# A change to a kernel

A Trainium2 kernel in Tile. Each change is traced through the code before it is run; then its result is given, and at the end why.

## The inputs

From the reference program:

~~~python
D_MODEL = 1024
BATCH = 1
SEQ = 1024
DEPTH = 1
HEAD_DIM = 64
N_Q_HEADS = 8
N_KV_HEADS = 2
WINDOW = 128
ATT_BLOCK = 128
N_BUCKETS = 32
MAX_DISTANCE = 128
REC_HEADS = 4
REC_KEY_DIM = 128
REC_VAL_DIM = 128
REC_CHUNK = 64
D_FF = 2816
PLE_DIM = 256
EPS = 1e-6
ATT_Q_W = N_Q_HEADS * HEAD_DIM
ATT_KV_W = N_KV_HEADS * HEAD_DIM
REC_K_W = REC_HEADS * REC_KEY_DIM
REC_V_W = REC_HEADS * REC_VAL_DIM
IN_W = ATT_Q_W + 2 * ATT_KV_W + 2 * REC_K_W + 2 * REC_V_W + 2 * D_MODEL
kernel_name = "hybrid_swa_hgrn2_macaron_block"
_drawn_inputs = setup_inputs
def setup_inputs(seed: int = 0) -> dict:
    key = jax.random.key(seed)
    ks = jax.random.split(key, 24)
    f32 = jnp.float32
    def nrm(k, shape, scale):
        return jax.random.normal(k, shape, f32) * scale
    def gain(k, shape):
        return 1.0 + 0.05 * jax.random.normal(k, shape, f32)
    return {
        "x": nrm(ks[0], (BATCH, SEQ, D_MODEL), 1.0),
        "p": nrm(ks[1], (DEPTH, BATCH, SEQ, PLE_DIM), 1.0),
        "rel_bias": nrm(ks[2], (N_BUCKETS, N_Q_HEADS), 0.5),
        "lb_param": nrm(ks[3], (DEPTH + 1, REC_K_W), 1.0),
        "norm_ffn1": gain(ks[4], (DEPTH, D_MODEL)),
        "w_ffn1_in": nrm(ks[5], (DEPTH, D_MODEL, 2 * D_FF), D_MODEL ** -0.5),
        "w_ffn1_out": nrm(ks[6], (DEPTH, D_FF, D_MODEL), D_FF ** -0.5),
        "norm_mix": gain(ks[7], (DEPTH, D_MODEL)),
        "w_in": nrm(ks[8], (DEPTH, D_MODEL, IN_W), D_MODEL ** -0.5),
        "attn_sinks": nrm(ks[9], (DEPTH, N_Q_HEADS), 1.0),
        "rec_norm": gain(ks[10], (DEPTH, REC_VAL_DIM)),
        "w_att_proj": nrm(ks[11], (DEPTH, ATT_Q_W, D_MODEL), ATT_Q_W ** -0.5),
        "w_rec_proj": nrm(ks[12], (DEPTH, REC_V_W, D_MODEL), REC_V_W ** -0.5),
        "w_out": nrm(ks[13], (DEPTH, D_MODEL, D_MODEL), D_MODEL ** -0.5),
        "norm_ffn2": gain(ks[14], (DEPTH, D_MODEL)),
        "w_ffn2_in": nrm(ks[15], (DEPTH, D_MODEL, 2 * D_FF), D_MODEL ** -0.5),
        "w_ffn2_out": nrm(ks[16], (DEPTH, D_FF, D_MODEL), D_FF ** -0.5),
        "norm_ple": gain(ks[17], (DEPTH, D_MODEL)),
        "w_ple_gate": nrm(ks[18], (DEPTH, D_MODEL, D_MODEL), D_MODEL ** -0.5),
        "w_ple_proj": nrm(ks[19], (DEPTH, PLE_DIM, D_MODEL), PLE_DIM ** -0.5),
        "norm_final": gain(ks[20], (D_MODEL,)),
    }
def setup_inputs(seed=0):
    import zlib
    import numpy as np
    out = dict(_drawn_inputs(seed))
    spreads = {}
    factors = {'norm_ffn1': 2.678,
     'attn_sinks': 8.0,
     'rec_norm': 3.9,
     'norm_ffn2': 3.284,
     'norm_ple': 54.312,
     'rel_bias': 3.733}
    for name, (base, spread) in spreads.items():
        noise = np.random.default_rng([zlib.crc32(name.encode()), seed]).standard_normal(out[name].shape)
        drawn = base * np.exp(spread * noise) if base else spread * noise
        out[name] = __import__('jax').numpy.asarray(drawn.astype(out[name].dtype))
    for name, factor in factors.items():
        out[name] = (out[name] * factor).astype(out[name].dtype)
    return out
~~~

## The kernel

This version passes the check below.

~~~python
from contextlib import ExitStack
import concourse.bass as bass
import concourse.tile as tile
from concourse import bass_utils, mybir
from concourse._compat import with_exitstack
F32 = mybir.dt.float32
F32R = mybir.dt.float32r
I32 = mybir.dt.int32
AF = mybir.ActivationFunctionType
ALU = mybir.AluOpType
AX = mybir.AxisListType
P = 128
T = 1024
HB = 512
D = 1024
DC = D // P
DFF = 2816
FC = DFF // P
PLE = 256
EPS = 1e-6
NEG = -1e30
ATT_SCALE = 64 ** -0.5
C_AQ, C_AK, C_AV, C_RQ, C_RF, C_RI, C_RG, C_GA, C_GB = 0, 512, 640, 768, 1280, 1792, 2304, 2816, 3840
NB = T // P
HALVES = (slice(0, HB), slice(HB, T))
R_FFN1, R_MIX, R_FFN2, R_PLE, R_FINAL, R_LB0, R_LB1, R_REC = 0, 8, 16, 24, 32, 40, 44, 48
N_ROWS = 49
@with_exitstack
def kernel_body(ctx: ExitStack, tc: tile.TileContext, x, p, rel_bias, lb_param, norm_ffn1, w_ffn1_in,
                      w_ffn1_out, norm_mix, w_in, attn_sinks, rec_norm, w_att_proj, w_rec_proj, w_out,
                      norm_ffn2, w_ffn2_in, w_ffn2_out, norm_ple, w_ple_gate, w_ple_proj, norm_final,
                      c_ident, c_onehot, c_negrow, c_levels, out):
    nc = tc.nc
    const = ctx.enter_context(tc.tile_pool(name="const", bufs=1))
    blk_pool = ctx.enter_context(tc.tile_pool(name="blk", bufs=38))
    stage = ctx.enter_context(tc.tile_pool(name="stage", bufs=3))
    scr_pool = ctx.enter_context(tc.tile_pool(name="scr", bufs=5))
    small = ctx.enter_context(tc.tile_pool(name="small", bufs=3))
    psum = ctx.enter_context(tc.tile_pool(name="psum", bufs=8, space=bass.MemoryType.PSUM))
    dram = ctx.enter_context(tc.tile_pool(name="dram", bufs=1, space=bass.MemoryType.DRAM))
    def blk(dt=F32, name="blk"):
        return blk_pool.tile([P, T], dt, name=name, tag="blk")
    def scr(name="scr"):
        return scr_pool.tile([P, HB], F32, name=name, tag="scr")
    def bank():
        return psum.tile([P, HB], F32, name="ps", tag="ps")
    def f32(t):
        return t.bitcast(F32)
    ident = const.tile([P, P], F32, name="ident")
    nc.sync.dma_start(ident, c_ident)
    levels = const.tile([P, 7 * 64], I32, name="levels")
    ones = const.tile([P, 1], F32, name="ones")
    nc.vector.memset(ones, 1.0)
    def split(src, dt_hi, dt_lo, hi_eng=None, lo_eng=None):
        (hi_eng or nc.scalar.copy)(dt_hi, src)
        (lo_eng or nc.vector).tensor_sub(dt_lo, src, f32(dt_hi))
    def load_w(src, kc):
        raw = stage.tile([P, kc * P], F32, name="wraw", tag="wraw")
        if callable(src):
            src(raw)
        else:
            nc.sync.dma_start(raw.rearrange("p (k c) -> p k c", c=P), src)
        hi = stage.tile([P, kc * P], F32R, name="whi", tag="whi")
        lo = stage.tile([P, kc * P], F32R, name="wlo", tag="wlo")
        split(raw, hi, lo)
        return hi, lo
    def passes(w, k, xhi, xlo):
        wh = w[0][:, k * P:(k + 1) * P]
        wl = w[1][:, k * P:(k + 1) * P]
        return (wh, xhi[k]), (wh, xlo[k]), (wl, xhi[k])
    side = []
    def side_step():
        if side:
            side[0][0] -= 1
            if side[0][0] == 0:
                side.pop(0)[1]()
    def gemm_steps(w, kc, xhi, xlo, ps):
        for k in range(kc):
            for n, (wk, xk) in enumerate(passes(w, k, xhi, xlo)):
                for b in range(2):
                    nc.tensor.matmul(ps[b], wk, xk[:, HALVES[b]], start=(k == 0 and n == 0),
                                     stop=(k == kc - 1 and n == 2))
            side_step()
            yield
    def gemm(src, kc, xhi, xlo):
        w = load_w(src, kc)
        ps = [bank(), bank()]
        for _ in gemm_steps(w, kc, xhi, xlo, ps):
            pass
        return ps
    def cols(w, c, n=P, k0=0, kc=DC):
        return w[k0 * P:(k0 + kc) * P, c:c + n].rearrange("(k p) c -> p k c", p=P)
    def stats(acc, n_feat, nt=NB):
        ps = bank()
        for t in range(nt):
            nc.tensor.matmul(ps[:, t:t + 1], acc[:, t * P:(t + 1) * P], ones, start=True, stop=True)
        v = small.tile([P, nt], F32, name="st_v", tag="st_v")
        nc.vector.tensor_scalar(v, ps[:, 0:nt], 1.0 / n_feat, EPS, ALU.mult, ALU.add)
        s = small.tile([P, nt], F32, name="st_s", tag="st_s")
        nc.scalar.activation(s, v, AF.Sqrt)
        r = small.tile([P, nt], F32, name="st_r", tag="st_r")
        nc.vector.reciprocal(r, s)
        for _ in range(1):
            r2 = small.tile([P, nt], F32, name="st_r2", tag="st_r2")
            nc.vector.tensor_mul(r2, r, r)
            nc.vector.tensor_mul(r2, r2, v)
            nc.vector.tensor_scalar(r2, r2, -0.5, 1.5, ALU.mult, ALU.add)
            rn = small.tile([P, nt], F32, name="st_r", tag="st_r")
            nc.vector.tensor_mul(rn, r, r2)
            r = rn
        return r
    def bcast(r, name):
        rb = blk(name=name)
        for b in range(2):
            ps = bank()
            for t in range(4):
                nc.tensor.transpose(ps[:, t * P:(t + 1) * P], r[:, 4 * b + t:4 * b + t + 1].to_broadcast([P, P]),
                                    ident)
            nc.scalar.copy(rb[:, HALVES[b]], ps)
        return rb
    R = {}
    def stats_later(acc, name):
        def first():
            R["r"] = stats(acc, D)
        def second():
            R["rstd"] = bcast(R["r"], "rstd")
        side.extend([[4, first], [3, second]])
    def add_square(acc, h, c):
        if c == 0:
            nc.scalar.activation(acc, h, AF.Square)
        else:
            for sl in HALVES:
                sq = scr("sq")
                nc.scalar.activation(sq, h[:, sl], AF.Square)
                nc.gpsimd.tensor_add(acc[:, sl], acc[:, sl], sq)
    def prep(h, gcol, name):
        hi = blk(F32R, name + "h")
        lo = blk(F32R, name + "l")
        for sl in HALVES:
            nc.scalar.activation(hi[:, sl], h[:, sl], AF.Copy, scale=gcol)
            nc.vector.scalar_tensor_tensor(lo[:, sl], h[:, sl], gcol, f32(hi)[:, sl], ALU.mult, ALU.subtract)
        return hi, lo
    rows = const.tile([64, P], F32, name="rows")
    nc.sync.dma_start(rows[R_FFN1:R_FFN1 + DC, :], norm_ffn1.rearrange("o (c q) -> (o c) q", q=P))
    xcol = []
    for c in range(DC):
        r = blk(name="xcol")
        for b in range(2):
            nc.sync.dma_start(r[:, HALVES[b]].rearrange("p (t q) -> p t q", q=P),
                              x[0, HALVES[b], c * P:(c + 1) * P].rearrange("(t p) q -> p t q", p=P))
        xcol.append(r)
    for r0, src in ((R_MIX, norm_mix), (R_FFN2, norm_ffn2), (R_PLE, norm_ple)):
        nc.scalar.dma_start(rows[r0:r0 + DC, :], src.rearrange("o (c q) -> (o c) q", q=P))
    nc.scalar.dma_start(rows[R_FINAL:R_FINAL + DC, :], norm_final.rearrange("(c q) -> c q", q=P))
    nc.scalar.dma_start(rows[R_LB0:R_LB0 + 8, :], lb_param.rearrange("l (c q) -> (l c) q", q=P))
    nc.scalar.dma_start(rows[R_REC:R_REC + 1, :], rec_norm)
    pcol = const.tile([P, N_ROWS], F32, name="pcol")
    def gain(r, c):
        return pcol[:, r + c:r + c + 1]
    ps = bank()
    nc.tensor.transpose(ps[:, 0:DC], rows[0:DC, :], ident[0:DC, 0:DC])
    nc.vector.tensor_copy(pcol[:, 0:DC], ps[:, 0:DC])
    hT = []
    acc = blk(name="acc")
    xg = []
    for c in range(DC):
        h = blk(name="hT")
        hi = blk(F32R, "xgh")
        lo = blk(F32R, "xgl")
        for b, sl in enumerate(HALVES):
            ps = bank()
            for t in range(4):
                nc.tensor.transpose(ps[:, t * P:(t + 1) * P], xcol[c][:, (4 * b + t) * P:(4 * b + t + 1) * P], ident)
            nc.scalar.activation(hi[:, sl], ps, AF.Copy, scale=gain(R_FFN1, c))
            nc.vector.scalar_tensor_tensor(lo[:, sl], ps, gain(R_FFN1, c), f32(hi)[:, sl], ALU.mult, ALU.subtract)
            (nc.vector.tensor_copy if b else nc.scalar.copy)(h[:, sl], ps)
        hT.append(h)
        xg.append((hi, lo))
    def first_stats():
        for c in range(DC):
            add_square(acc, hT[c], c)
    def first_acc():
        R["r"] = stats(acc, D)
    def first_rstd():
        R["rstd"] = bcast(R["r"], "rstd")
    side.extend([[6, first_stats], [9, first_acc], [1, first_rstd]])
    def small_params():
        ps = bank()
        nc.tensor.transpose(ps[:, 0:N_ROWS], rows[0:N_ROWS, :], ident[0:N_ROWS, 0:N_ROWS])
        nc.vector.tensor_copy(pcol[:, DC:], ps[:, DC:N_ROWS])
    sinks = const.tile([P, 8], F32, name="sinks")
    lb = const.tile([P, 4], F32, name="lb")
    lb1 = const.tile([P, 4], F32, name="lb1")
    reld = dram.tile([8, P * 384], F32, name="reld")
    def parameters():
        small_params()
        nc.scalar.dma_start(levels, c_levels)
        rel_t = const.tile([32, 8], F32, name="rel_t")
        nc.scalar.dma_start(rel_t, rel_bias)
        onehot = blk(name="onehot")
        nc.scalar.dma_start(onehot[0:32, 0:384], c_onehot)
        nc.scalar.dma_start(onehot[0:8, 384:768], c_negrow)
        nc.scalar.dma_start(sinks, attn_sinks.to_broadcast([P, 8]))
        ps = bank()
        nc.tensor.matmul(ps[0:8, 0:384], rel_t, onehot[0:32, 0:384], start=True, stop=True)
        relrow = small.tile([8, 384], F32, name="relrow", bufs=1)
        nc.vector.tensor_add(relrow, ps[0:8, 0:384], onehot[0:8, 384:768])
        nc.scalar.dma_start(reld.rearrange("h (r k) -> h r k", k=384),
                            relrow.rearrange("h (o k) -> h o k", o=1).to_broadcast([8, P, 384]))
        lbm = small.tile([P, 4], F32, name="lbm", bufs=1)
        nc.vector.tensor_max(lbm, pcol[:, R_LB0:R_LB0 + 4], pcol[:, R_LB1:R_LB1 + 4])
        lbe = small.tile([P, 2, 4], F32, name="lbe", bufs=1)
        for j, r in enumerate((R_LB0, R_LB1)):
            nc.vector.tensor_sub(lbe[:, j, :], pcol[:, r:r + 4], lbm)
        nc.scalar.activation(lbe, lbe, AF.Exp)
        lbs = small.tile([P, 4], F32, name="lbs", bufs=1)
        nc.vector.tensor_add(lbs, lbe[:, 0, :], lbe[:, 1, :])
        nc.vector.reciprocal(lbs, lbs)
        nc.vector.tensor_mul(lb, lbe[:, 0, :], lbs)
        nc.vector.tensor_scalar(lb1, lb, -1.0, 1.0, ALU.mult, ALU.add)
    side.append([20, parameters])
    GROUPS = (6, 6, 5, 5)
    def swiglu(hT, xg, w_up, w_down, next_row, after):
        xhi = [a for a, _ in xg]
        xlo = [a for _, a in xg]
        f0 = 0
        nxt = []
        acc = None
        for gi, gn in enumerate(GROUPS):
            ghi, glo = [], []
            for f in range(f0, f0 + gn):
                wg = load_w(cols(w_up, f * P), DC)
                wu = load_w(cols(w_up, DFF + f * P), DC)
                pg, pu = [bank(), bank()], [bank(), bank()]
                sg = gemm_steps(wg, DC, xhi, xlo, pg)
                su = gemm_steps(wu, DC, xhi, xlo, pu)
                if f == 0:
                    for _ in zip(sg, su):
                        pass
                for _ in sg:
                    pass
                for _ in su:
                    pass
                gh, gl = blk(F32R, "gh"), blk(F32R, "gl")
                for b, sl in enumerate(HALVES):
                    a = scr("a")
                    nc.vector.tensor_mul(a, pg[b], R["rstd"][:, sl])
                    nc.scalar.activation(a, a, AF.Silu)
                    u = scr("u")
                    nc.vector.tensor_mul(u, pu[b], R["rstd"][:, sl])
                    nc.gpsimd.tensor_mul(a, a, u)
                    nc.scalar.copy(gh[:, sl], a)
                    nc.vector.tensor_sub(gl[:, sl], a, f32(gh)[:, sl])
                ghi.append(gh)
                glo.append(gl)
            last = gi == len(GROUPS) - 1
            for c in range(DC):
                ps = gemm(cols(w_down, c * P, P, f0, gn), gn, ghi, glo)
                for b, sl in enumerate(HALVES):
                    nc.vector.scalar_tensor_tensor(hT[c][:, sl], ps[b], 0.5, hT[c][:, sl], ALU.mult, ALU.add)
                if last:
                    if acc is None:
                        acc = blk(name="acc")
                    nxt.append(prep(hT[c], gain(next_row, c), "xg"))
                    add_square(acc, hT[c], c)
                    after(c)
            f0 += gn
        return nxt, acc
    hspill = dram.tile([DC, P, T], F32, name="hspill")
    def spill(c):
        nc.sync.dma_start(hspill[c], hT[c])
    xg, acc = swiglu(hT, xg, w_ffn1_in[0], w_ffn1_out[0], R_MIX, spill)
    stats_later(acc, "mix")
    W = w_in[0]
    xhi = [a for a, _ in xg]
    xlo = [a for _, a in xg]
    tasks = {}
    queue = []
    def proj_task(src, name):
        w = load_w(src, DC)
        ps = [bank(), bank()]
        yield from gemm_steps(w, DC, xhi, xlo, ps)
        o = blk(name=name)
        for b, sl in enumerate(HALVES):
            nc.vector.tensor_mul(o[:, sl], ps[b], R["rstd"][:, sl])
        tasks[name] = o
    def gate_task(j, c):
        w = load_w(cols(W, (C_GA, C_GB)[j] + c * P), DC)
        ps = [bank(), bank()]
        yield from gemm_steps(w, DC, xhi, xlo, ps)
        for b, sl in enumerate(HALVES):
            o = scr("gl")
            nc.vector.tensor_mul(o, ps[b], R["rstd"][:, sl])
            nc.sync.dma_start(gspill[j, c, :, sl], o)
    def pump(n):
        while n and queue:
            try:
                next(queue[0])
                n -= 1
            except StopIteration:
                queue.pop(0)
    def need(name):
        while name not in tasks:
            pump(1)
        return tasks.pop(name)
    def to_tok(src, name):
        o = blk(name=name)
        for b in range(2):
            ps = bank()
            for t in range(4):
                c = 4 * b + t
                nc.tensor.transpose(ps[:, t * P:(t + 1) * P], src[:, c * P:(c + 1) * P], ident)
            nc.scalar.copy(o[:, HALVES[b]], ps)
        return o
    def load_aq(i):
        def load(raw):
            rv = raw.rearrange("p (k j c) -> p k j c", j=2, c=64)
            for j in range(2):
                nc.sync.dma_start(rv[:, :, j, :], cols(W, C_AQ + (4 * j + i) * 64, 64))
        return load
    gspill = dram.tile([2, DC, P, T], F32, name="gspill")
    gates = [gate_task(j, c) for c in range(DC) for j in range(2)]
    def head_tasks(hh):
        return [proj_task(cols(W, c0 + hh * P), f"{n}{hh}")
                for n, c0 in (("ri", C_RI), ("rf", C_RF), ("rq", C_RQ), ("rg", C_RG))]
    queue += [proj_task(cols(W, C_AV), "av"), proj_task(load_aq(0), "aq0"), proj_task(cols(W, C_AK), "ak")]
    queue += [proj_task(load_aq(i), f"aq{i}") for i in range(1, 4)]
    queue += head_tasks(0) + gates[:6]
    for hh in range(1, 4):
        queue += head_tasks(hh)
    queue += gates[6:]
    bias = [blk(name="bias") for _ in range(2)]
    for j in range(2):
        src = bass.AP(reld.tensor, reld.offset + j * 4 * P * 384 + 127, [[383, P], [P * 384, 4], [1, 256]])
        nc.scalar.dma_start(bias[j].rearrange("p (h k) -> p h k", k=256), src)
    avT = need("av")
    aq = {0: need("aq0")}
    av = to_tok(avT, "av")
    ak = need("ak")
    def attention(i, u, q, dst):
        n0 = 2 * u
        s = blk(name="s")
        sv = s.rearrange("p (j n k) -> p j n k", j=2, n=2)
        for j in range(2):
            ps = bank()
            rows_ = slice(64 * j, 64 * j + 64)
            for m in range(2):
                n = n0 + m
                k0 = max(n - 1, 0) * P
                k1 = (n + 1) * P
                off = m * 256 + 256 - (k1 - k0)
                nc.tensor.matmul(ps[:, off:(m + 1) * 256], q[rows_, n * P:(n + 1) * P], ak[rows_, k0:k1],
                                 start=True, stop=True)
            bj = bias[j][:, i * 256:(i + 1) * 256]
            pv = ps.rearrange("p (n k) -> p n k", n=2)
            if n0 == 0:
                nc.vector.memset(sv[:, j, 0, 0:P], NEG)
                nc.vector.scalar_tensor_tensor(sv[:, j, 0, P:], pv[:, 0, P:], ATT_SCALE, bj[:, P:],
                                               ALU.mult, ALU.add)
                nc.vector.scalar_tensor_tensor(sv[:, j, 1, :], pv[:, 1, :], ATT_SCALE, bj, ALU.mult, ALU.add)
            else:
                nc.vector.scalar_tensor_tensor(
                    sv[:, j], pv, ATT_SCALE, bj.rearrange("p (o k) -> p o k", o=1).to_broadcast([P, 2, 256]),
                    ALU.mult, ALU.add)
        sink = sinks[:, i:i + 5:4].rearrange("p (j o) -> p j o", o=1).to_broadcast([P, 2, 2])
        m4 = small.tile([P, 2, 2], F32, name="m4", tag="m4")
        nc.vector.tensor_reduce(m4, sv, AX.X, ALU.max)
        nc.vector.tensor_max(m4, m4, sink)
        d4 = small.tile([P, 2, 2], F32, name="d4", tag="d4")
        nc.vector.tensor_sub(d4, sink, m4)
        nm4 = small.tile([P, 2, 2], F32, name="nm4", tag="nm4")
        nc.vector.tensor_scalar_mul(nm4, m4, -1.0)
        den = small.tile([P, 2, 2], F32, name="den", tag="den")
        for j in range(2):
            for m in range(2):
                nc.scalar.activation(sv[:, j, m, :], sv[:, j, m, :], AF.Exp, bias=nm4[:, j, m:m + 1],
                                     accum_out=den[:, j, m:m + 1])
        nc.scalar.activation(d4, d4, AF.Exp)
        nc.vector.tensor_add(den, den, d4)
        nc.vector.reciprocal(den, den)
        nc.vector.tensor_tensor(
            out=s.rearrange("p (a k) -> p a k", k=256), in0=s.rearrange("p (a k) -> p a k", k=256),
            in1=den.rearrange("p j (n o) -> p (j n) o", o=1).to_broadcast([P, 4, 256]), op=ALU.mult)
        yield
        sts = []
        for j in range(2):
            pt = bank()
            for a in range(4):
                if n0 == 0 and a == 0:
                    continue
                nc.tensor.transpose(pt[:, a * P:(a + 1) * P], s[:, (4 * j + a) * P:(4 * j + a + 1) * P], ident)
            a0 = P if n0 == 0 else 0
            st = scr("pT")
            nc.scalar.copy(st[:, a0:], pt[:, a0:])
            sts.append(st)
        yield
        po = bank()
        for j in range(2):
            st = sts[j]
            for m in range(2):
                n = n0 + m
                ks = [kb for kb in range(2) if n - 1 + kb >= 0]
                for kb in ks:
                    nc.tensor.matmul(po[64 * j:64 * j + 64, m * P:(m + 1) * P],
                                     av[:, (n - 1 + kb) * P + 64 * j:(n - 1 + kb) * P + 64 * j + 64],
                                     st[:, (2 * m + kb) * P:(2 * m + kb + 1) * P],
                                     start=(kb == ks[0]), stop=(kb == 1))
        nc.scalar.copy(dst[:, n0 * P:(n0 + 2) * P], po[:, 0:2 * P])
    def split_blk(src, name):
        hi, lo = blk(F32R, name + "h"), blk(F32R, name + "l")
        for sl in HALVES:
            split(src[:, sl], hi[:, sl], lo[:, sl])
        return hi, lo
    atts = []
    units = []
    outs = []
    for step in range(16 + 2):
        if step < 16:
            i, u = divmod(step, 4)
            if u == 0:
                q = aq.pop(0) if i == 0 else need(f"aq{i}")
                o = blk(name="att")
                outs.append(o)
            units.append(attention(i, u, q, o))
            next(units[step])
            pump(2)
        if 1 <= step <= 16:
            next(units[step - 1])
            pump(2)
        if step >= 2:
            next(units[step - 2], None)
            pump(2)
            if step % 4 == 1:
                atts.append(split_blk(outs[(step - 2) // 4], "as"))
    def pairs(ap, b):
        v = ap.rearrange("p (n x b) -> p n x b", x=2, b=b)
        return v[:, :, 0, :], v[:, :, 1, :]
    def hgrn(hh):
        vT = need(f"ri{hh}")
        f = need(f"rf{hh}")
        q = need(f"rq{hh}")
        rg = need(f"rg{hh}")
        k = blk(name="rk")
        for sl in HALVES:
            nc.scalar.activation(f[:, sl], f[:, sl], AF.Sigmoid)
            nc.vector.tensor_scalar(f[:, sl], f[:, sl], lb1[:, hh:hh + 1], lb[:, hh:hh + 1], ALU.mult, ALU.add)
            nc.vector.tensor_scalar(k[:, sl], f[:, sl], -1.0, 1.0, ALU.mult, ALU.add)
        nc.scalar.activation(rg, rg, AF.Sigmoid)
        yield
        vtok = to_tok(vT, "ri")
        yield
        at = blk(name="at")
        for b in range(2):
            ps = bank()
            for t in range(4):
                cs = slice((4 * b + t) * P, (4 * b + t + 1) * P)
                nc.tensor.matmul(ps[:, t * P:(t + 1) * P], k[:, cs], q[:, cs], start=True, stop=True)
            nc.vector.tensor_tensor(
                out=at[:, HALVES[b]].rearrange("p (c t) -> p c t", t=P), in0=ps.rearrange("p (c t) -> p c t", t=P),
                in1=ident.rearrange("p (o t) -> p o t", o=1).to_broadcast([P, 4, P]), op=ALU.mult)
        yield
        nc.gpsimd.tensor_mul(q, q, f)
        yield
        qs, ks, fl = q, k, f
        for lv in range(7):
            b = 1 << lv
            nb = 64 // b
            ps = bank()
            qu = qs.rearrange("p (c n x b) -> p c n x b", c=NB, x=2, b=b)[:, :, :, 1, :]
            for c in range(NB):
                nc.tensor.matmul(ps[:, c * 64:(c + 1) * 64], ks[:, c * P:(c + 1) * P], qu[:, c],
                                 start=True, stop=True)
            nc.vector.copy_predicated(
                at.rearrange("p (c n x b) -> p c n x b", c=NB, x=2, b=b)[:, :, :, 1, :],
                levels[:, lv * 64:(lv + 1) * 64].rearrange("p (o n b) -> p o n b", o=1, b=b)
                .to_broadcast([P, NB, nb, b]),
                ps.rearrange("p (c n b) -> p c n b", c=NB, b=b))
            n = T // b // 2
            fv = fl[:, 0:2 * n].rearrange("p (n x) -> p n x", x=2)
            fL, fU = fv[:, :, 0:1], fv[:, :, 1:2]
            kl, _ = pairs(ks, b)
            _, qu2 = pairs(qs, b)
            nc.gpsimd.tensor_tensor(out=qu2, in0=qu2, in1=fL.to_broadcast([P, n, b]), op=ALU.mult)
            nc.vector.tensor_tensor(out=kl, in0=kl, in1=fU.to_broadcast([P, n, b]), op=ALU.mult)
            fn = scr("F")
            nc.vector.tensor_tensor(out=fn[:, 0:n].rearrange("p (n x) -> p n x", x=1), in0=fL, in1=fU, op=ALU.mult)
            fl = fn
            yield
        kt = to_tok(ks, "kst")
        yield
        S = blk(name="S")
        dps = [bank(), bank()]
        for c in range(NB - 1):
            cs = slice(c * P, (c + 1) * P)
            d = dps[c // 4][:, (c % 4) * P:(c % 4 + 1) * P]
            nc.tensor.matmul(d, kt[:, cs], vtok[:, cs], start=True, stop=True)
            nx = S[:, (c + 1) * P:(c + 2) * P]
            if c == 0:
                nc.vector.tensor_copy(nx, d)
            else:
                nc.vector.scalar_tensor_tensor(nx, S[:, cs], fl[:, c:c + 1], d, ALU.mult, ALU.add)
        yield
        yield
        o = blk(name="rec")
        for b in range(2):
            ps = bank()
            for t in range(4):
                c = 4 * b + t
                cs = slice(c * P, (c + 1) * P)
                nc.tensor.matmul(ps[:, t * P:(t + 1) * P], vtok[:, cs], at[:, cs], start=True, stop=(c == 0))
                if c:
                    nc.tensor.matmul(ps[:, t * P:(t + 1) * P], S[:, cs], qs[:, cs], start=False, stop=True)
            nc.scalar.copy(o[:, HALVES[b]], ps)
        sq = blk(name="rsq")
        nc.scalar.activation(sq, o, AF.Square)
        yield
        r = stats(sq, P)
        yield
        rr = bcast(r, "rrstd")
        nc.gpsimd.tensor_mul(rg, rg, rr)
        nc.vector.scalar_tensor_tensor(o, o, gain(R_REC, 0), rg, ALU.mult, ALU.mult)
        recs.append(o)
    recs = []
    for hh in range(4):
        for _ in hgrn(hh):
            pump(2)
    recs = [split_blk(a, "rs") for a in recs]
    while queue:
        pump(1)
    def load_att_proj(c):
        def load(raw):
            for j in range(2):
                nc.sync.dma_start(
                    raw[64 * j:64 * j + 64, :].rearrange("p (k c) -> p k c", c=P),
                    w_att_proj[0, 256 * j:256 * j + 256, c * P:(c + 1) * P].rearrange("(k p) c -> p k c", p=64))
        return load
    def load_gates(c):
        g = []
        for j in range(2):
            t = blk(name="gate")
            nc.sync.dma_start(t, gspill[j, c])
            nc.scalar.activation(t, t, AF.Sigmoid)
            g.append(t)
        return g
    ms = []
    gts = {0: load_gates(0)}
    for c in range(DC):
        if c + 1 < DC:
            gts[c + 1] = load_gates(c + 1)
        ga, gb = gts.pop(c)
        pa = gemm(load_att_proj(c), 4, [a for a, _ in atts], [a for _, a in atts])
        pb = gemm(cols(w_rec_proj[0], c * P, P, 0, 4), 4, [a for a, _ in recs], [a for _, a in recs])
        mh, ml = blk(F32R, "mh"), blk(F32R, "ml")
        for b, sl in enumerate(HALVES):
            nc.vector.tensor_mul(ga[:, sl], pa[b], ga[:, sl])
            nc.vector.tensor_mul(gb[:, sl], pb[b], gb[:, sl])
            nc.gpsimd.tensor_add(ga[:, sl], ga[:, sl], gb[:, sl])
            split(ga[:, sl], mh[:, sl], ml[:, sl])
        ms.append((mh, ml))
    acc = blk(name="acc")
    xg = []
    for c in range(DC):
        h = blk(name="hT")
        nc.sync.dma_start(h, hspill[c])
        ps = gemm(cols(w_out[0], c * P), DC, [a for a, _ in ms], [a for _, a in ms])
        for b, sl in enumerate(HALVES):
            nc.vector.tensor_add(h[:, sl], ps[b], h[:, sl])
        xg.append(prep(h, gain(R_FFN2, c), "xg"))
        add_square(acc, h, c)
        nc.sync.dma_start(hspill[c], h)
    stats_later(acc, "f2")
    hT = []
    for c in range(DC):
        h = blk(name="hT")
        nc.sync.dma_start(h, hspill[c])
        hT.append(h)
    xg, acc = swiglu(hT, xg, w_ffn2_in[0], w_ffn2_out[0], R_PLE, lambda c: None)
    stats_later(acc, "ple")
    prow = [blk(name="prow") for _ in range(2)]
    for c in range(2):
        nc.sync.dma_start(prow[c].rearrange("p (t q) -> p t q", q=P),
                          p[0, 0, :, c * P:(c + 1) * P].rearrange("(t p) q -> p t q", p=P))
    pt = []
    orow = {}
    def embed():
        for j in range(2):
            ph, pl = blk(F32R, "ph"), blk(F32R, "pl")
            for b, sl in enumerate(HALVES):
                ps = bank()
                for t in range(4):
                    nc.tensor.transpose(ps[:, t * P:(t + 1) * P],
                                        prow[j][:, (4 * b + t) * P:(4 * b + t + 1) * P], ident)
                split(ps, ph[:, sl], pl[:, sl])
            pt.append((ph, pl))
    def product(src, kc, xs, sl):
        w = load_w(src, kc)
        ps = bank()[:, 0:sl.stop - sl.start]
        for k in range(kc):
            for n, (wk, xk) in enumerate(passes(w, k, [a for a, _ in xs], [a for _, a in xs])):
                nc.tensor.matmul(ps, wk, xk[:, sl], start=(k == 0 and n == 0), stop=(k == kc - 1 and n == 2))
            side_step()
        return ps
    def turn(c, t0, n, hg):
        ps = bank()
        for t in range(n):
            nc.tensor.transpose(ps[:, t * P:(t + 1) * P], hg[:, t * P:(t + 1) * P], ident)
            (nc.scalar.copy if t % 2 else nc.vector.tensor_copy)(
                orow[t0 + t][:, c * P:(c + 1) * P], ps[:, t * P:(t + 1) * P])
    def final(t0, n, acc):
        r = stats(acc, D, n)
        for t in range(n):
            o = orow.pop(t0 + t)
            if t % 2:
                nc.scalar.activation(o, o, AF.Copy, scale=r[:, t:t + 1])
            else:
                nc.vector.tensor_scalar_mul(o, o, r[:, t:t + 1])
            nc.sync.dma_start(out[0, (t0 + t) * P:(t0 + t + 1) * P, :], o)
    turns, finals = [], []
    for g0, gn in ((0, 4), (4, 2), (6, 2)):
        sl = slice(g0 * P, (g0 + gn) * P)
        width = gn * P
        acc = scr_pool.tile([P, HB], F32, name="facc", tag="facc", bufs=2)[:, 0:width]
        for c in range(DC):
            pg = product(cols(w_ple_gate[0], c * P), DC, xg, sl)
            if not pt:
                embed()
            if turns:
                turn(*turns.pop(0))
            if c == 1 and finals:
                final(*finals.pop(0))
            if c == 0:
                for t in range(gn):
                    orow[g0 + t] = blk(name="orow")
            pp = product(cols(w_ple_proj[0], c * P, P, 0, 2), 2, pt, sl)
            h = hT[c][:, sl]
            g = scr("g")[:, 0:width]
            nc.vector.tensor_mul(g, pg, R["rstd"][:, sl])
            nc.scalar.activation(g, g, AF.Sigmoid)
            nc.vector.tensor_mul(g, pp, g)
            nc.vector.tensor_add(h, h, g)
            hg = scr("hg")[:, 0:width]
            nc.gpsimd.tensor_scalar_mul(hg, h, gain(R_FINAL, c))
            if c == 0:
                nc.scalar.activation(acc, h, AF.Square)
            else:
                sq = scr("sq")[:, 0:width]
                nc.scalar.activation(sq, h, AF.Square)
                nc.vector.tensor_add(acc, acc, sq)
            turns.append((c, g0, gn, hg))
        finals.append((g0, gn, acc))
    turn(*turns.pop(0))
    final(*finals.pop(0))
_INS = ['x', 'p', 'rel_bias', 'lb_param', 'norm_ffn1', 'w_ffn1_in', 'w_ffn1_out', 'norm_mix', 'w_in',
        'attn_sinks', 'rec_norm', 'w_att_proj', 'w_rec_proj', 'w_out', 'norm_ffn2', 'w_ffn2_in', 'w_ffn2_out',
        'norm_ple', 'w_ple_gate', 'w_ple_proj', 'norm_final']
def _constants():
    import numpy as np
    ident = np.eye(P, dtype=np.float32)
    dist = 255 - np.arange(384)
    n = np.maximum(dist, 0)
    large = 16 + (np.log(np.maximum(n, 1) / 16) / np.log(128 / 16) * 16).astype(np.int32)
    bucket = np.where(n < 16, n, np.minimum(large, 31))
    valid = (dist >= 0) & (dist < 128)
    onehot = ((np.arange(32)[:, None] == bucket[None, :]) & valid[None, :]).astype(np.float32)
    negrow = np.broadcast_to(np.where(valid, 0.0, NEG).astype(np.float32), (8, 384))
    lev = np.zeros((P, 7, 64), np.int32)
    s = np.arange(P)
    for lv in range(7):
        b = 1 << lv
        u = np.arange(P).reshape(-1, 2, b)[:, 1, :].reshape(-1)
        lev[:, lv, :] = ((s[:, None] // (2 * b)) == (u[None, :] // (2 * b))) & ((s[:, None] // b) % 2 == 0)
    return [("ident", ident), ("onehot", onehot), ("negrow", negrow), ("levels", lev.reshape(P, 7 * 64))]
def kernel(**inputs):
    import numpy as _np
    import concourse.bacc as _bacc
    import concourse.tile as _tile
    from concourse import mybir as _mybir
    from concourse.bass_utils import run_bass_kernel_spmd as _run
    nc = _bacc.Bacc("TRN2", target_bir_lowering=False, num_devices=1)
    arrays, args = {}, []
    for name, a in [(n, inputs[n]) for n in _INS] + _constants():
        a = _np.ascontiguousarray(a)
        arrays[f"in_{name}_dram"] = a
        args.append(nc.dram_tensor(f"in_{name}_dram", a.shape, _mybir.dt.from_np(a.dtype),
                                   kind="ExternalInput").ap())
    args.append(nc.dram_tensor("out_0_dram", (1, T, D), F32, kind="ExternalOutput").ap())
    with _tile.TileContext(nc) as tc:
        kernel_body(tc, *args)
    r = _run(nc, [arrays], core_ids=[0])
    return r.results[0]["out_0_dram"]
~~~

## The check

Each version is built for the chip and then run in the instruction-level simulator with its race detector on. The run must end, and the outputs must be finite and agree with the reference within bounds. A version can fail by a data race, a semaphore race, a deadlock, NaN or inf, wrong values, a read of memory that it has not written, or a refusal by the build. The simulator fills memory that was never written with NaN and refuses most reads of bytes that still belong to an earlier tile. Tile gives a tile its slot at its first write; tiles of one tag take their slots in the order in which the code first writes them, while other ready work may be reordered; a deadlock over slots is found when the kernel is built. The race detector takes semaphore waits and drains, with what follows from them, as order. Queue order serves between TensorE's matmuls and transposes, except in the row-tile case below; on another engine it does not order a compute instruction's write after an earlier compute instruction's read, whatever the distance. It also counts as data races, when nothing orders them, two engines on one PSUM bank and 32-partition quadrant, reads included; two matmuls from different row tiles of one tiling mode into one bank and quadrant; and two Pool instructions in which different Q7 cores both read or both write the same 16 partitions, the cores being counted from each operand's start partition. A wait on an engine's compute instruction covers its earlier compute instructions. Most reads of SBUF or PSUM bytes last written under another tensor's name are refused, padding included.

## Change 1, to the kernel above

~~~diff
--- before.py
+++ after.py
@@ -49,17 +49,22 @@
     ident = const.tile([P, P], F32, name="ident")
     nc.sync.dma_start(ident, c_ident)
     levels = const.tile([P, 7 * 64], I32, name="levels")
-    ones = const.tile([P, 1], F32, name="ones")
-    nc.vector.memset(ones, 1.0)
+    warm = const.tile([P, 1], F32, name="warm")
+    nc.vector.memset(warm, 0.0)
+    nc.scalar.activation(warm, warm, AF.Silu)
     def split(src, dt_hi, dt_lo, hi_eng=None, lo_eng=None):
         (hi_eng or nc.scalar.copy)(dt_hi, src)
         (lo_eng or nc.vector).tensor_sub(dt_lo, src, f32(dt_hi))
-    def load_w(src, kc):
+    def load_raw(src, kc):
         raw = stage.tile([P, kc * P], F32, name="wraw", tag="wraw")
         if callable(src):
             src(raw)
         else:
             nc.sync.dma_start(raw.rearrange("p (k c) -> p k c", c=P), src)
+        return raw
+    def load_w(src, kc):
+        return split_w(load_raw(src, kc), kc)
+    def split_w(raw, kc):
         hi = stage.tile([P, kc * P], F32R, name="whi", tag="whi")
         lo = stage.tile([P, kc * P], F32R, name="wlo", tag="wlo")
         split(raw, hi, lo)
@@ -91,11 +96,15 @@
     def cols(w, c, n=P, k0=0, kc=DC):
         return w[k0 * P:(k0 + kc) * P, c:c + n].rearrange("(k p) c -> p k c", p=P)
     def stats(acc, n_feat, nt=NB):
-        ps = bank()
-        for t in range(nt):
-            nc.tensor.matmul(ps[:, t:t + 1], acc[:, t * P:(t + 1) * P], ones, start=True, stop=True)
         v = small.tile([P, nt], F32, name="st_v", tag="st_v")
-        nc.vector.tensor_scalar(v, ps[:, 0:nt], 1.0 / n_feat, EPS, ALU.mult, ALU.add)
+        for t0 in range(0, nt, 4):
+            n = min(4, nt - t0)
+            ps = bank()
+            for t in range(n):
+                nc.tensor.transpose(ps[:, t * P:(t + 1) * P], acc[:, (t0 + t) * P:(t0 + t + 1) * P], ident)
+            nc.vector.tensor_reduce(v[:, t0:t0 + n], ps[:, 0:n * P].rearrange("p (t q) -> p t q", q=P), AX.X,
+                                    ALU.add)
+        nc.vector.tensor_scalar(v, v, 1.0 / n_feat, EPS, ALU.mult, ALU.add)
         s = small.tile([P, nt], F32, name="st_s", tag="st_s")
         nc.scalar.activation(s, v, AF.Sqrt)
         r = small.tile([P, nt], F32, name="st_r", tag="st_r")
@@ -124,6 +133,7 @@
             R["r"] = stats(acc, D)
         def second():
             R["rstd"] = bcast(R["r"], "rstd")
+        R.pop("rstd", None)
         side.extend([[4, first], [3, second]])
     def add_square(acc, h, c):
         if c == 0:
@@ -142,18 +152,31 @@
         return hi, lo
     rows = const.tile([64, P], F32, name="rows")
     nc.sync.dma_start(rows[R_FFN1:R_FFN1 + DC, :], norm_ffn1.rearrange("o (c q) -> (o c) q", q=P))
-    xcol = []
-    for c in range(DC):
+    def load_x(c):
         r = blk(name="xcol")
         for b in range(2):
             nc.sync.dma_start(r[:, HALVES[b]].rearrange("p (t q) -> p t q", q=P),
                               x[0, HALVES[b], c * P:(c + 1) * P].rearrange("(t p) q -> p t q", p=P))
-        xcol.append(r)
+        return r
+    W1 = w_ffn1_in[0]
+    xcol, raws = [], []
+    for c in range(DC):
+        xcol.append(load_x(c))
+        if c in (1, 3):
+            raws.append(load_raw(cols(W1, DFF * len(raws)), DC))
     for r0, src in ((R_MIX, norm_mix), (R_FFN2, norm_ffn2), (R_PLE, norm_ple)):
-        nc.scalar.dma_start(rows[r0:r0 + DC, :], src.rearrange("o (c q) -> (o c) q", q=P))
-    nc.scalar.dma_start(rows[R_FINAL:R_FINAL + DC, :], norm_final.rearrange("(c q) -> c q", q=P))
-    nc.scalar.dma_start(rows[R_LB0:R_LB0 + 8, :], lb_param.rearrange("l (c q) -> (l c) q", q=P))
-    nc.scalar.dma_start(rows[R_REC:R_REC + 1, :], rec_norm)
+        nc.sync.dma_start(rows[r0:r0 + DC, :], src.rearrange("o (c q) -> (o c) q", q=P))
+    nc.sync.dma_start(rows[R_FINAL:R_FINAL + DC, :], norm_final.rearrange("(c q) -> c q", q=P))
+    nc.sync.dma_start(rows[R_LB0:R_LB0 + 8, :], lb_param.rearrange("l (c q) -> (l c) q", q=P))
+    nc.sync.dma_start(rows[R_REC:R_REC + 1, :], rec_norm)
+    nc.sync.dma_start(levels, c_levels)
+    rel_t = const.tile([32, 8], F32, name="rel_t")
+    nc.sync.dma_start(rel_t, rel_bias)
+    onehot = blk(name="onehot")
+    nc.sync.dma_start(onehot[0:32, 0:384], c_onehot)
+    nc.sync.dma_start(onehot[0:8, 384:768], c_negrow)
+    sinks = const.tile([P, 8], F32, name="sinks")
+    nc.sync.dma_start(sinks, attn_sinks.to_broadcast([P, 8]))
     pcol = const.tile([P, N_ROWS], F32, name="pcol")
     def gain(r, c):
         return pcol[:, r + c:r + c + 1]
@@ -163,6 +186,7 @@
     hT = []
     acc = blk(name="acc")
     xg = []
+    firsts = []
     for c in range(DC):
         h = blk(name="hT")
         hi = blk(F32R, "xgh")
@@ -176,36 +200,36 @@
             (nc.vector.tensor_copy if b else nc.scalar.copy)(h[:, sl], ps)
         hT.append(h)
         xg.append((hi, lo))
+        if c in (1, 3):
+            firsts.append(split_w(raws.pop(0), DC))
     def first_stats():
         for c in range(DC):
-            add_square(acc, hT[c], c)
+            for b, sl in enumerate(HALVES):
+                if c == 0:
+                    nc.scalar.activation(acc[:, sl], hT[c][:, sl], AF.Square)
+                else:
+                    sq = scr("sq")
+                    nc.scalar.activation(sq, hT[c][:, sl], AF.Square)
+                    (nc.vector if b else nc.gpsimd).tensor_add(acc[:, sl], acc[:, sl], sq)
     def first_acc():
         R["r"] = stats(acc, D)
     def first_rstd():
         R["rstd"] = bcast(R["r"], "rstd")
-    side.extend([[6, first_stats], [9, first_acc], [1, first_rstd]])
+    side.extend([[4, first_stats], [18, first_acc], [3, first_rstd]])
     def small_params():
         ps = bank()
         nc.tensor.transpose(ps[:, 0:N_ROWS], rows[0:N_ROWS, :], ident[0:N_ROWS, 0:N_ROWS])
         nc.vector.tensor_copy(pcol[:, DC:], ps[:, DC:N_ROWS])
-    sinks = const.tile([P, 8], F32, name="sinks")
     lb = const.tile([P, 4], F32, name="lb")
     lb1 = const.tile([P, 4], F32, name="lb1")
     reld = dram.tile([8, P * 384], F32, name="reld")
     def parameters():
         small_params()
-        nc.scalar.dma_start(levels, c_levels)
-        rel_t = const.tile([32, 8], F32, name="rel_t")
-        nc.scalar.dma_start(rel_t, rel_bias)
-        onehot = blk(name="onehot")
-        nc.scalar.dma_start(onehot[0:32, 0:384], c_onehot)
-        nc.scalar.dma_start(onehot[0:8, 384:768], c_negrow)
-        nc.scalar.dma_start(sinks, attn_sinks.to_broadcast([P, 8]))
         ps = bank()
         nc.tensor.matmul(ps[0:8, 0:384], rel_t, onehot[0:32, 0:384], start=True, stop=True)
         relrow = small.tile([8, 384], F32, name="relrow", bufs=1)
         nc.vector.tensor_add(relrow, ps[0:8, 0:384], onehot[0:8, 384:768])
-        nc.scalar.dma_start(reld.rearrange("h (r k) -> h r k", k=384),
+        nc.sync.dma_start(reld.rearrange("h (r k) -> h r k", k=384),
                             relrow.rearrange("h (o k) -> h o k", o=1).to_broadcast([8, P, 384]))
         lbm = small.tile([P, 4], F32, name="lbm", bufs=1)
         nc.vector.tensor_max(lbm, pcol[:, R_LB0:R_LB0 + 4], pcol[:, R_LB1:R_LB1 + 4])
@@ -218,8 +242,23 @@
         nc.vector.reciprocal(lbs, lbs)
         nc.vector.tensor_mul(lb, lbe[:, 0, :], lbs)
         nc.vector.tensor_scalar(lb1, lb, -1.0, 1.0, ALU.mult, ALU.add)
-    side.append([20, parameters])
+    side.append([30, parameters])
     GROUPS = (6, 6, 5, 5)
+    def activate(waiting, ghi, glo):
+        while waiting:
+            pg, pu = waiting.pop(0)
+            gh, gl = blk(F32R, "gh"), blk(F32R, "gl")
+            for b, sl in enumerate(HALVES):
+                a = scr("a")
+                nc.vector.tensor_mul(a, pg[b], R["rstd"][:, sl])
+                nc.scalar.activation(a, a, AF.Silu)
+                u = scr("u")
+                nc.vector.tensor_mul(u, pu[b], R["rstd"][:, sl])
+                nc.gpsimd.tensor_mul(a, a, u)
+                nc.scalar.copy(gh[:, sl], a)
+                nc.vector.tensor_sub(gl[:, sl], a, f32(gh)[:, sl])
+            ghi.append(gh)
+            glo.append(gl)
     def swiglu(hT, xg, w_up, w_down, next_row, after):
         xhi = [a for a, _ in xg]
         xlo = [a for _, a in xg]
@@ -227,32 +266,26 @@
         nxt = []
         acc = None
         for gi, gn in enumerate(GROUPS):
-            ghi, glo = [], []
+            ghi, glo, waiting = [], [], []
             for f in range(f0, f0 + gn):
-                wg = load_w(cols(w_up, f * P), DC)
-                wu = load_w(cols(w_up, DFF + f * P), DC)
+                if firsts:
+                    wg, wu = firsts.pop(0), firsts.pop(0)
+                else:
+                    wg = load_w(cols(w_up, f * P), DC)
+                    wu = load_w(cols(w_up, DFF + f * P), DC)
                 pg, pu = [bank(), bank()], [bank(), bank()]
                 sg = gemm_steps(wg, DC, xhi, xlo, pg)
                 su = gemm_steps(wu, DC, xhi, xlo, pu)
-                if f == 0:
+                if side:
                     for _ in zip(sg, su):
                         pass
                 for _ in sg:
                     pass
                 for _ in su:
                     pass
-                gh, gl = blk(F32R, "gh"), blk(F32R, "gl")
-                for b, sl in enumerate(HALVES):
-                    a = scr("a")
-                    nc.vector.tensor_mul(a, pg[b], R["rstd"][:, sl])
-                    nc.scalar.activation(a, a, AF.Silu)
-                    u = scr("u")
-                    nc.vector.tensor_mul(u, pu[b], R["rstd"][:, sl])
-                    nc.gpsimd.tensor_mul(a, a, u)
-                    nc.scalar.copy(gh[:, sl], a)
-                    nc.vector.tensor_sub(gl[:, sl], a, f32(gh)[:, sl])
-                ghi.append(gh)
-                glo.append(gl)
+                waiting.append((pg, pu))
+                if "rstd" in R:
+                    activate(waiting, ghi, glo)
             last = gi == len(GROUPS) - 1
             for c in range(DC):
                 ps = gemm(cols(w_down, c * P, P, f0, gn), gn, ghi, glo)
@@ -332,7 +365,7 @@
     bias = [blk(name="bias") for _ in range(2)]
     for j in range(2):
         src = bass.AP(reld.tensor, reld.offset + j * 4 * P * 384 + 127, [[383, P], [P * 384, 4], [1, 256]])
-        nc.scalar.dma_start(bias[j].rearrange("p (h k) -> p h k", k=256), src)
+        nc.sync.dma_start(bias[j].rearrange("p (h k) -> p h k", k=256), src)
     avT = need("av")
     aq = {0: need("aq0")}
     av = to_tok(avT, "av")
@@ -592,8 +625,7 @@
                                         prow[j][:, (4 * b + t) * P:(4 * b + t + 1) * P], ident)
                 split(ps, ph[:, sl], pl[:, sl])
             pt.append((ph, pl))
-    def product(src, kc, xs, sl):
-        w = load_w(src, kc)
+    def product(w, kc, xs, sl):
         ps = bank()[:, 0:sl.stop - sl.start]
         for k in range(kc):
             for n, (wk, xk) in enumerate(passes(w, k, [a for a, _ in xs], [a for _, a in xs])):
@@ -610,46 +642,60 @@
         r = stats(acc, D, n)
         for t in range(n):
             o = orow.pop(t0 + t)
-            if t % 2:
-                nc.scalar.activation(o, o, AF.Copy, scale=r[:, t:t + 1])
-            else:
-                nc.vector.tensor_scalar_mul(o, o, r[:, t:t + 1])
-            nc.sync.dma_start(out[0, (t0 + t) * P:(t0 + t + 1) * P, :], o)
+            nc.scalar.activation(o[:, HALVES[0]], o[:, HALVES[0]], AF.Copy, scale=r[:, t:t + 1])
+            nc.vector.tensor_scalar_mul(o[:, HALVES[1]], o[:, HALVES[1]], r[:, t:t + 1])
+            for sl in HALVES:
+                nc.sync.dma_start(out[0, (t0 + t) * P:(t0 + t + 1) * P, sl], o[:, sl])
     turns, finals = [], []
-    for g0, gn in ((0, 4), (4, 2), (6, 2)):
-        sl = slice(g0 * P, (g0 + gn) * P)
-        width = gn * P
-        acc = scr_pool.tile([P, HB], F32, name="facc", tag="facc", bufs=2)[:, 0:width]
-        for c in range(DC):
-            pg = product(cols(w_ple_gate[0], c * P), DC, xg, sl)
-            if not pt:
-                embed()
-            if turns:
-                turn(*turns.pop(0))
-            if c == 1 and finals:
-                final(*finals.pop(0))
-            if c == 0:
-                for t in range(gn):
-                    orow[g0 + t] = blk(name="orow")
-            pp = product(cols(w_ple_proj[0], c * P, P, 0, 2), 2, pt, sl)
-            h = hT[c][:, sl]
-            g = scr("g")[:, 0:width]
-            nc.vector.tensor_mul(g, pg, R["rstd"][:, sl])
-            nc.scalar.activation(g, g, AF.Sigmoid)
-            nc.vector.tensor_mul(g, pp, g)
-            nc.vector.tensor_add(h, h, g)
-            hg = scr("hg")[:, 0:width]
+    def gate_chunk(c, t0, n, acc, wg, wp):
+        sl = slice(t0 * P, (t0 + n) * P)
+        width = n * P
+        pg = product(wg, DC, xg, sl)
+        if not pt:
+            embed()
+        while turns:
+            turn(*turns.pop(0))
+        pp = product(wp, 2, pt, sl)
+        while finals and finals[0][3] <= 0:
+            final(*finals.pop(0)[:3])
+        for f in finals:
+            f[3] -= 1
+        h = hT[c][:, sl]
+        g = scr("g")[:, 0:width]
+        nc.vector.tensor_mul(g, pg, R["rstd"][:, sl])
+        nc.scalar.activation(g, g, AF.Sigmoid)
+        nc.vector.tensor_mul(g, pp, g)
+        nc.vector.tensor_add(h, h, g)
+        hg = scr("hg")[:, 0:width]
+        if c == DC - 1:
+            nc.vector.tensor_scalar_mul(hg, h, gain(R_FINAL, c))
+        else:
             nc.gpsimd.tensor_scalar_mul(hg, h, gain(R_FINAL, c))
-            if c == 0:
-                nc.scalar.activation(acc, h, AF.Square)
-            else:
-                sq = scr("sq")[:, 0:width]
-                nc.scalar.activation(sq, h, AF.Square)
-                nc.vector.tensor_add(acc, acc, sq)
-            turns.append((c, g0, gn, hg))
-        finals.append((g0, gn, acc))
-    turn(*turns.pop(0))
-    final(*finals.pop(0))
+        if c == 0:
+            for t in range(n):
+                orow[t0 + t] = blk(name="orow")
+            nc.scalar.activation(acc, h, AF.Square)
+        else:
+            sq = scr("sq")[:, 0:width]
+            nc.scalar.activation(sq, h, AF.Square)
+            nc.vector.tensor_add(acc, acc, sq)
+        turns.append((c, t0, n, hg))
+        if c == DC - 1:
+            finals.append([t0, n, acc, 0])
+    for parts in ([(0, 4, 0)], [(4, 2, 0), (6, 2, 1)]):
+        fa = scr_pool.tile([P, HB], F32, name="facc", tag="facc", bufs=2)
+        accs = [fa[:, (t0 % 4) * P:(t0 % 4 + n) * P] for t0, n, _ in parts]
+        ws = {}
+        for c in range(DC + parts[-1][2]):
+            if c < DC:
+                ws[c] = (load_w(cols(w_ple_gate[0], c * P), DC), load_w(cols(w_ple_proj[0], c * P, P, 0, 2), 2))
+            for (t0, n, lag), acc in zip(parts, accs):
+                if 0 <= c - lag < DC:
+                    gate_chunk(c - lag, t0, n, acc, *ws[c - lag])
+    while turns:
+        turn(*turns.pop(0))
+    for f in finals:
+        final(*f[:3])
 _INS = ['x', 'p', 'rel_bias', 'lb_param', 'norm_ffn1', 'w_ffn1_in', 'w_ffn1_out', 'norm_mix', 'w_in',
         'attn_sinks', 'rec_norm', 'w_att_proj', 'w_rec_proj', 'w_out', 'norm_ffn2', 'w_ffn2_in', 'w_ffn2_out',
         'norm_ple', 'w_ple_gate', 'w_ple_proj', 'norm_final']
~~~

### Trace

1. Hunks, in order.
- `ones` is dropped; `warm` is added and Silu is run on it in place.
- `load_w` is split into `load_raw` (tag `wraw`, 3 slots) and `split_w` (tags `whi`, `wlo`, 3 slots each).
- `stats` now takes transposes into a bank for each group of four and reduces on Vector, in place of matmuls with `ones`.
- `stats_later` pops `R["rstd"]`.
- `load_x`, early `raws` and parameter DMAs move to the sync queue; `onehot`, `rel_t` and `sinks` move earlier.
- `firsts` holds two split weights.
- `first_stats` is split by half; the side counters become 4, 18, 3, then 30.
- `activate` with a `waiting` list replaces the inline gating; zip runs while `side` is non-empty.
- The bias DMAs move to sync.
- The tail becomes `gate_chunk` with `ws`, `lag` and `finals` counters.

2. `warm`. `nc.vector.memset(warm, 0.0)` writes [P,1] before the Silu reads it. Tile orders Vector to Scalar. Every former reader of `ones` was in `stats`, and those matmuls are gone. Nothing is left undefined.

3. `stats`. With nt=8, t0=0 and 4: each `ps` gets four 128-column transposes, 512 fp32, one bank. `tensor_reduce` views [P,4,128] and sums over q, writing `v[:, 0:4]` then `v[:, 4:8]`. Before, column t held the sum over the 128 feature partitions of `acc` for each token; the transposed block summed along its free axis gives the same quantity. With n=2 only `ps[:, 0:256]` is written and read. The `v` tile is written in full before the in-place `tensor_scalar`. One PSUM input per Vector instruction is legal. The cost is that `stats(acc, D)` now needs two banks, against one before.

4. Early loads. `raws` at c=1 is `cols(W1, 0)`, at c=3 `cols(W1, 2816)`: the gate and up columns of f=0. Two of three `wraw` slots are held, and `firsts` takes two of three `whi`/`wlo` slots. For f=1, `load_w` takes the third slot for `wg`, and `wu` takes the slot that f=0's `wg` leaves once its matmuls end; those are traced earlier and need nothing later. Block slots: 8 `xcol`, 1 `onehot`, 1 `acc`, 24 for `h`, `hi`, `lo`: 34 of 38. No starvation there. `rows` is fully written to row 48 before `small_params` transposes it.

5. `R.pop("rstd", None)` in `stats_later`. After the first swiglu the side list is [4, 3], so `rstd` is set at step 7 of the `av` task, whose `gemm_steps` has 8 steps; the multiply by `R["rstd"]` follows. In the tail, the first `product` has 8 `side_step` calls, also reaching 7 before `gate_chunk` reads it. Name lookups are sound.

6. The side counters against the banks. In the old code 6+9+1=16 put the whole chain within f=0, whose gemms took 4 banks, leaving 4. New: `[[4, first_stats], [18, first_acc], [3, first_rstd]]`. Where does `first_acc` fall?
 - f=0: `zip(sg, su)` gives 8 steps of `sg` and 8 of `su`, so 16 side steps. Step 4 runs `first_stats`; 12 more leave the counter of `first_acc` at 6.
 - After f=0, `waiting.append((pg, pu))`; `"rstd" in R` is false, as `R` began empty, so nothing reads those four banks.
 - f=1: `pg, pu = [bank(), bank()], [bank(), bank()]`. Side is still non-empty, so zip alternates: step 17 is `sg` k=0 (first write of `pg[0]`, `pg[1]`), step 18 is `su` k=0 (first write of `pu[0]`, `pu[1]`). All 8 slots of tag `ps` are now owned.
 - Steps 19 to 21 follow; at step 22, `su` k=2, `first_acc` runs `stats(acc, D)`, whose `ps = bank()` asks for a ninth bank.

7. Can a slot come free for it? The pool is `bufs=8`, each tile [P,512] fp32, that is 2 KiB, one bank; the Trainium skill gives 8 banks per partition, so there are no others. The holders are f=0's four and f=1's four; earlier banks from the transposes are already drained. A tile is released after all its accessors. For f=0 the accessors include `nc.vector.tensor_mul(a, pg[b], R["rstd"][:, sl])`, traced only by `activate` at the end of f=1. Its second operand is the tile from `bcast(R["r"], "rstd")`, which reads `r`, which comes from `v`, which is reduced out of the very bank that is being asked for. f=1's banks are read by the same `activate` with the same `rstd`. So the ninth bank waits for a release that waits for the ninth bank.

8. Could reordering dissolve this? Tiles of one tag are first written in code order, so f=1's four banks take slots ahead of the stats bank whatever other work moves. The cycle has no timing in it: bank, transpose, reduce, `rstd`, evacuation, bank. It closes on every schedule.

9. The tail, with the same question on weights. In the second `parts`, `ws[c]` holds two `whi`/`wlo` tiles and part (6, 2, 1) lags by one. At c=1, `ws[0]` holds two slots, the gate weight of `ws[1]` takes the third, and its projection weight needs a fourth of three. The slot of `ws[0]`'s gate frees after `gate_chunk(0, 6, ...)`, traced after `gate_chunk(1, 4, ...)`, whose `pp = product(wp, 2, pt, sl)` uses the unsplit projection weight. The bank of that `pp` must be first written before the bank of the later `pg`, so the later `pg` cannot overtake it. This is a second circular wait, independent of the first.

10. Remaining tail. `accs` are disjoint columns 0:256 and 256:512 of `fa`. `orow` is created at c=0 and `turn` for that chunk comes in a later call, so the lookup is sound. `final` splits each row by halves on Scalar and Vector and stores both halves. For (0,4) the turn of c=7 is drained by the `while turns` in the next `gate_chunk`, ahead of `final`. Values look right if they could be reached.

11. Weighing. The arithmetic, operands and names hold. Two slot cycles do not: the PSUM one in the first swiglu, met first, with 8 banks held by products that need `rstd` while `stats` needs a ninth; and the `whi`/`wlo` one in the tail. Both are properties of the traced order, so the forecast is a deadlock found while the kernel is built, before any value is computed.

Verdict before the run: it deadlocks (chance of passing: 3 in 100).

### Result

The version deadlocked.

~~~text
DeadlockException: Deadlock detected!
Tile ps_491 (needed by I-492, InstMatmult from kernel.py::104) is waiting for a slot of tag 'ps' (without tag= or offset=, a tile's tag is its name) of pool 'psum' (bufs=8); all of that tag's slots are held by ps_294, ps_295, ps_296, ps_297, ps_450, ps_451, ps_452, ps_453.
Tile whi_761 (needed by I-763, InstTensorCopy from kernel.py::56) is waiting for a slot of tag 'whi' (without tag= or offset=, a tile's tag is its name) of pool 'stage' (bufs=3); all of that tag's slots are held by whi_625, whi_631, whi_755.
Tile wraw_1032 (needed by I-1033, InstDMACopy from kernel.py::63) is waiting for a slot of tag 'wraw' (without tag= or offset=, a tile's tag is its name) of pool 'stage' (bufs=3); all of that tag's slots are held by wraw_759, wraw_902, wraw_908.
If the tiles on a line above must be live at the same time, raise bufs= for their tag or give some of them another tag.
  line 733, in kernel: with _tile.TileContext(nc) as tc:
~~~

## Trying a fix

Steps 6 and 7 found it: `ps_491` is the `stats` bank, `ps_294` to `ps_297` belong to f=0, `ps_450` to `ps_453` to f=1. The `whi_761` and `wraw_1032` waits are backlog. A repair can place both callbacks before f=1's `pu`; step 9's tail cycle needs mending too.

~~~diff
--- before.py
+++ after.py
@@ -216,5 +216,5 @@
     def first_rstd():
         R["rstd"] = bcast(R["r"], "rstd")
-    side.extend([[4, first_stats], [18, first_acc], [3, first_rstd]])
+    side.extend([[4, first_stats], [18, first_acc], [2, first_rstd]])
     def small_params():
         ps = bank()
@@ -277,5 +277,5 @@
                 sg = gemm_steps(wg, DC, xhi, xlo, pg)
                 su = gemm_steps(wu, DC, xhi, xlo, pu)
-                if side:
+                if side and not waiting:
                     for _ in zip(sg, su):
                         pass
@@ -648,5 +648,6 @@
                 nc.sync.dma_start(out[0, (t0 + t) * P:(t0 + t + 1) * P, sl], o[:, sl])
     turns, finals = [], []
-    def gate_chunk(c, t0, n, acc, wg, wp):
+    def gate_chunk(c, t0, n, acc, wg):
+        wp = load_w(cols(w_ple_proj[0], c * P, P, 0, 2), 2)
         sl = slice(t0 * P, (t0 + n) * P)
         width = n * P
@@ -689,8 +690,8 @@
         for c in range(DC + parts[-1][2]):
             if c < DC:
-                ws[c] = (load_w(cols(w_ple_gate[0], c * P), DC), load_w(cols(w_ple_proj[0], c * P, P, 0, 2), 2))
+                ws[c] = load_w(cols(w_ple_gate[0], c * P), DC)
             for (t0, n, lag), acc in zip(parts, accs):
                 if 0 <= c - lag < DC:
-                    gate_chunk(c - lag, t0, n, acc, *ws[c - lag])
+                    gate_chunk(c - lag, t0, n, acc, ws[c - lag])
     while turns:
         turn(*turns.pop(0))
~~~

In f=1, `sg` now runs alone over side steps 17 to 24; `stats` at 22 and `bcast` at 24 find two banks outside the six held, and `pu` is written afterwards. In the tail, two gate weights and one projection weight fill three slots, and each release is traced before the next need. No space is added. The risk is block slots: group 0 can reach exactly 38 with `onehot`. A further hidden fault is possible but less likely than a pass. Chance of passing: 86 in 100.

The patched version passed the check.

The run confirms that the patched version builds and computes the right values; it was not run on a chip. The patch cures the PSUM cycle. It gives up the alternation of gate and up products in f=1, and in the second pass it loads each projection weight twice. The tail hunks were not run alone, so no run proves their need. Counters that bring both callbacks due within f=0's 16 steps were another place.

## Why change 1 failed

Tiles of one tag take slots in the order in which the code first writes them, so a tile that the holders' last readers depend on must be written before the slots run out. The order comes from the check's terms, the holders of the slots from the message; the Trainium skill's PSUM page gives 8 banks. Before the change both statistics callbacks fell due within f=0, where only its four banks were open.

On a chip. The build stops while the instructions are being ordered, so no program exists and nothing reaches a chip.

The trace in hindsight. Steps 6 to 8 decided it, and they hold: 16 side steps in f=0, the opening of f=1's banks at steps 17 and 18, the ninth bank at step 22, and release only through `rstd`. Step 1 is wrong in one detail that changes nothing: the loads in `load_x` were on the sync queue before the change too, and the early `raws` are new there.

Step 9's second cycle follows from the code, four weights against three slots, but no message line names it. The patched version mends it together with the first fault, so no run shows it alone.

The first result settled only that the build stops. The patched version's pass also bears out the arithmetic of steps 3 and 10, with the counters and the tail's weight loads changed.

To carry over. When consumption of PSUM products is deferred until a statistic exists, count the banks held at the very side step where that statistic asks for its own bank, and again at the step that produces what the consumers read. Slots go in code order, so the total must stay within `bufs` at both.
